# Hybrid attention and HGRN transformer block with gated FFN and embedding gate

A Trainium2 kernel in Tile, and a series of changes to it. Each change is traced through the code, then its result is given.

The kernel streams each weight matrix in 256-row chunks of 512 columns through `load_w`, and `split_w` divides every chunk into an F32R part `hi` and a remainder `lo`. For each chunk `mm` issues TensorE matmuls of the split features with the split weights into `gemm` tiles, one PSUM bank per token half, and the last chunk of a block calls its `evac` and then its `done`, if it has one (the first block queues both). Most other work (feature transposes, norms, attention, the HGRN scan) is cut into stages on `hi_q` and `lo_q`; a trip of the main loop moves one stage, if any is queued, to `pend` and runs it after the trip's matmuls, while `ensure` runs stages early until the next chunk's features are in `ready`. SBUF regions `r0` to `r18` are single-slot tags that different phases reuse, and tracked dependencies order the engines. The last gate block keeps its split weights in regions and runs half 0 in the main loop and half 1 in a closing loop.

## The inputs

The reference program's inputs, by name, type and shape:

~~~text
x: float32 [1, 256, 2048]
p: float32 [1, 1, 256, 256]
norm_mix: float32 [1, 2048]
w_in: float32 [1, 2048, 11264]
hgrn_norm: float32 [1, 1024]
w_proj_a: float32 [1, 1024, 2048]
w_proj_b: float32 [1, 1024, 2048]
w_out: float32 [1, 2048, 2048]
norm_ffn: float32 [1, 2048]
w_gate_up: float32 [1, 2048, 11264]
w_down: float32 [1, 5632, 2048]
w_ple: float32 [1, 256, 2048]
w_ple_gate: float32 [1, 2048, 2048]
rel_bias: float32 [32, 8]
hgrn_lb_logits: float32 [2, 1024]
norm_final: float32 [2048]
~~~

## The kernel

This version passes the check below.

~~~python
import math
from collections import deque
from contextlib import ExitStack
import numpy as np
import concourse.bass as bass
import concourse.tile as tile
from concourse import mybir
from concourse._compat import with_exitstack
from concourse.masks import make_identity
F32 = mybir.dt.float32
F32R = mybir.dt.float32r
AF = mybir.ActivationFunctionType
OP = mybir.AluOpType
AX = mybir.AxisListType
P = 128
D = 2048
SEQ = 256
HEADS = 8
D_FF = 5632
EPS = 1e-6
NBUCKET = 32
EXACT = 16
MAX_DIST = 128
NEG = -1.0e30
def bucket_onehot():
    n = np.arange(SEQ)[::-1]
    large = EXACT + np.floor(np.log(np.maximum(n, EXACT) / EXACT) / math.log(MAX_DIST / EXACT)
                             * (NBUCKET - EXACT) + 1e-9).astype(np.int64)
    b = np.where(n < EXACT, n, np.minimum(large, NBUCKET - 1))
    return (np.arange(NBUCKET)[:, None] == b[None, :]).astype(np.float32)
@with_exitstack
def hybrid_block_kernel(ctx: ExitStack, tc: tile.TileContext, x, p, norm_mix, w_in, hgrn_norm, w_proj_a,
                        w_proj_b, w_out, norm_ffn, w_gate_up, w_down, w_ple, w_ple_gate, rel_bias,
                        lb_logits, norm_final, onehot, out):
    nc = tc.nc
    RAW, SPL, WARM = 5, 3, 8
    ahead = SPL - 1
    consts = ctx.enter_context(tc.tile_pool(name="consts", bufs=1))
    regs = ctx.enter_context(tc.tile_pool(name="regs", bufs=1))
    wpool = ctx.enter_context(tc.tile_pool(name="wpool", bufs=1))
    dram = ctx.enter_context(tc.tile_pool(name="dram", bufs=1, space=bass.MemoryType.DRAM))
    pg = ctx.enter_context(tc.tile_pool(name="pg", bufs=4, space=bass.MemoryType.PSUM))
    pt = ctx.enter_context(tc.tile_pool(name="pt", bufs=2, space=bass.MemoryType.PSUM))
    pa = ctx.enter_context(tc.tile_pool(name="pa", bufs=2, space=bass.MemoryType.PSUM))
    ctx.enter_context(tc.manual_schedule())
    def region(i, shape, dtype=F32):
        return regs.tile(shape, dtype, tag=f"r{i}", name=f"r{i}")
    def tok_tile(i):
        return region(i, [P, 2, 1024])
    def feat_tile(i):
        return region(i, [P, 4, 2, SEQ], F32R)
    def flat(w):
        return w.rearrange("a k n -> (a k) n") if len(w.shape) == 3 else w
    w_in, w_proj_a, w_proj_b, w_out, w_gate_up, w_down, w_ple, w_ple_gate = map(
        flat, (w_in, w_proj_a, w_proj_b, w_out, w_gate_up, w_down, w_ple, w_ple_gate))
    xd = x.rearrange("b (h p) d -> p (b h) d", p=P)
    pd = p.rearrange("a b (h p) d -> p (a b h) d", p=P)
    od = out.rearrange("b (h p) d -> p (b h) d", p=P)
    def rows(v):
        if len(v.shape) == 1:
            return v.rearrange("(r c) -> r c", c=P)
        return v.rearrange("a (r c) -> (a r) c", c=P)
    blocks = []
    def block(w, col, feats, evac, done=None, keep=None):
        blocks.append(dict(w=w, col=col, feats=feats, evac=evac, done=done, keep=keep))
    chunks = []
    nop = lambda: None
    pend, hi_q, lo_q = deque(), deque(), deque()
    ready = set()
    def load_w(i):
        b, c = chunks[i]
        t = wpool.tile([P, 2, 512], F32, tag="raw", name="raw", bufs=RAW)
        b["raw"][c] = t
        w = b["w"]
        nc.sync.dma_start(t, w[c * 256:(c + 1) * 256, b["col"]:b["col"] + 512].rearrange(
            "(k p) n -> p k n", p=P))
    def split_w(i, pieces=1):
        b, c = chunks[i]
        raw = b["raw"].pop(c)
        if b["keep"]:
            hl = regs.tile([P, 2, 2, 512], F32R, tag="r%d" % b["keep"][c], name="wkeep")
            hi, lo = hl[:, 0], hl[:, 1]
        else:
            hi = wpool.tile([P, 2, 512], F32R, tag="whi", name="whi", bufs=SPL)
            lo = wpool.tile([P, 2, 512], F32R, tag="wlo", name="wlo", bufs=SPL)
        n = 2 // pieces
        for k in range(0, 2, n):
            ks = slice(k, k + n)
            nc.scalar.copy(hi[:, ks], raw[:, ks])
            nc.vector.tensor_tensor(out=lo[:, ks], in0=raw[:, ks], in1=hi[:, ks].bitcast(F32), op=OP.subtract)
        b["hl"][c] = (hi, lo)
    def ensure(i):
        if i >= len(chunks):
            return
        b, c = chunks[i]
        for kt in (2 * c, 2 * c + 1):
            key = b["feats"][0], kt
            while key not in ready:
                (pend or hi_q or lo_q).popleft()()
    def mm(b, c, halves, first=None):
        hi, lo = b["hl"][c]
        if c == 0:
            b.setdefault("ps", {}).update({half: pg.tile([P, 512], F32, name="gemm") for half in halves})
        last = 2 * c + 2 == b["nk"]
        todo = [(half, k, n) for half in halves for k in range(2) for n in range(4)]
        if c == 0:
            todo.sort(key=lambda e: (e[1], e[2] == 2, e[0]))
        begun, left = set(), {half: 8 for half in halves}
        for half, k, n in todo:
            t, j = b["feats"][1](2 * c + k)
            s = slice(half * P, half * P + P)
            x = t[:, j, int(n in (1,3)), s]
            w = (hi, hi, lo, lo)[n][:, k, :]
            left[half] -= 1
            nc.tensor.matmul(b["ps"][half], lhsT=x, rhs=w, start=c == 0 and half not in begun,
                             stop=last and not left[half])
            begun.add(half)
        if last:
            pss = [(half, b["ps"].pop(half)) for half in halves]
            if b is blocks[0]:
                hi_q.append(lambda: (b["evac"](pss), b["done"](halves)))
                return
            b["evac"](pss)
            if b["done"]:
                b["done"](halves)
    ident = consts.tile([P, P], F32, name="ident")
    small = lambda n, name: consts.tile([P, n], F32, name=name)
    def to_feat(name, kt0, src, dst, gain=None, n=4, j0=0):
        def stage(s):
            def go():
                ps = pt.tile([P, 2, SEQ], F32, name="tp")
                for k in range(2):
                    for half in range(2):
                        nc.tensor.transpose(ps[:, k, half * P:half * P + P], src(2 * s + k, half), ident)
                split_x(ps, dst(), j0 + 2 * s, gain and gain(2 * s), gain and gain(2 * s + 1))
                ready.add((name, kt0 + 2 * s))
                ready.add((name, kt0 + 2 * s + 1))
            return go
        return [stage(s) for s in range(n // 2)]
    def by_kt(t):
        return t.rearrange("p a n -> p (a n)").rearrange("p (k t) -> p k t", t=SEQ)
    def turn(src, tz):
        st = {}
        def first():
            st["t"], st["z"] = tz()
            for half in range(2):
                nc.vector.transpose(st["t"][:, half, :], src()[:, half, :])
        def move(i):
            def go():
                t = st["t"][32 * i:32 * i + 32].rearrange("p a (k c) -> p a k c", c=P)
                z = st["z"].rearrange("p k (a c) -> p a k c", a=2)
                for j in range(4):
                    nc.scalar.copy(z[32 * j:32 * j + 32, :, :, 32 * i:32 * i + 32],
                                   t[:, :, :, 32 * j:32 * j + 32])
            return go
        return [first] + [move(i) for i in range(4)]
    def to_feat2(name, kt0, src, tz, dst, gain=None):
        st = {}
        def keep():
            st["z"] = tz()
            return st["z"]
        def split(s):
            def go():
                split_x(st["z"][1][:, 2 * s:2 * s + 2, :], dst(), 2 * s, gain and gain(2 * s),
                        gain and gain(2 * s + 1))
                ready.update(((name, kt0 + 2 * s), (name, kt0 + 2 * s + 1)))
            return go
        return turn(src, keep) + [split(0), split(1)]
    def split_x(ps, d, j, g0=None, g1=None):
        if g0 is None:
            nc.scalar.copy(d[:, j:j + 2, 0, :], ps)
            nc.vector.tensor_tensor(out=d[:, j:j + 2, 1, :], in0=ps, in1=d[:, j:j + 2, 0, :].bitcast(F32),
                                    op=OP.subtract)
            return
        for k, g in enumerate((g0, g1)):
            nc.scalar.activation(d[:, j + k, 0, :], ps[:, k, :], AF.Copy, scale=g)
            nc.vector.scalar_tensor_tensor(d[:, j + k, 1, :], ps[:, k, :], g, d[:, j + k, 0, :].bitcast(F32),
                                           op0=OP.mult, op1=OP.subtract)
    def rstd(r, ss, count, n):
        v, t = small(n, "rs_v%d" % n), small(n, "rs_t%d" % n)
        nc.vector.tensor_scalar(v, ss, 1.0 / count, EPS, op0=OP.mult, op1=OP.add)
        nc.scalar.activation(t, v, AF.Sqrt)
        nc.vector.reciprocal(r, t)
        if n == 1:
            nc.vector.scalar_tensor_tensor(t, r, r, v, op0=OP.mult, op1=OP.mult)
        else:
            nc.vector.tensor_tensor(out=t, in0=r, in1=r, op=OP.mult)
            nc.vector.tensor_tensor(out=t, in0=t, in1=v, op=OP.mult)
        nc.vector.tensor_scalar(t, t, -0.5, 1.5, op0=OP.mult, op1=OP.add)
        nc.vector.tensor_tensor(out=r, in0=r, in1=t, op=OP.mult)
    junk = consts.tile([P, 512], F32, name="junk")
    junk2 = regs.tile([P, 512], F32, tag="pf", name="junk2")
    def sumsq(src, acc, dve=False):
        if dve:
            nc.vector.scalar_tensor_tensor(junk2, src, 1.0, src, op0=OP.mult, op1=OP.mult, accum_out=acc)
        else:
            nc.scalar.activation(junk, src, AF.Square, accum_out=acc)
    def norm_r(r, ssb, n=2):
        s = small(n, "ss_%d" % n)
        nc.vector.tensor_reduce(s, ssb, axis=AX.X, op=OP.add)
        rstd(r, s, D, n)
    ss = [consts.tile([P, 2, 4], F32, name=f"ssq_{i}") for i in range(3)]
    r1, r2, r3 = (small(2, f"r_{i}") for i in range(3))
    T = {}
    vrow = consts.tile([40, P], F32, name="vrow")
    vec = consts.tile([P, 40], F32, name="vec")
    lbt = consts.tile([P, 4, 8], F32, name="lbt")
    rb = consts.tile([NBUCKET, HEADS], F32, name="rb")
    G_FFN, G_HGRN, LB = 0, 16, 24
    col = lambda base, j: vec[:, base + j:base + j + 1]
    lb_col = lambda h: lbt[:, 0, h:h + 1]
    oml_col = lambda h: lbt[:, 1, h:h + 1]
    tok = {}
    def dest(key, reg, c):
        def get():
            if key not in tok:
                tok[key] = region(reg, [P, 2, 2, 512])
            return tok[key]
        return lambda half: get()[:, c, half, :]
    def by_head(key, h, half):
        return tok[key][:, h // 4, half, (h % 4) * P:(h % 4) * P + P]
    def head_t(key, h):
        return tok[key][:, h // 4].rearrange("p a n -> p (a n)")[:, (h % 4) * SEQ:(h % 4) * SEQ + SEQ]
    def turn_block(key, c):
        def tz():
            return regs.tile([P, 2, 512], F32, tag="r17", name="turn"), by_kt(tok[key][:, c])
        return turn(lambda: tok[key][:, c], tz)
    def evac_scaled(d):
        def go(pss):
            for half, ps in pss:
                if half == 0:
                    nc.scalar.activation(d(half), ps, AF.Copy, scale=r1[:, 0:1])
                else:
                    nc.vector.tensor_scalar(d(half), ps, r1[:, 1:2], None, op0=OP.mult)
        return go
    def evac_act(d, fn):
        def go(pss):
            for half, ps in pss:
                nc.scalar.activation(d(half), ps, fn, scale=r1[:, half:half + 1])
        return go
    hT = {}
    def feats(name, store):
        return (name, lambda kt: (store[kt // 4], kt % 4))
    fh = feats("h", hT)
    names = [("q", 8, 0), ("k", 9, 1024), ("v", 10, 2048), ("qb", 13, 3072), ("ib", 14, 5120),
             ("fb", 11, 4096), ("gb", 12, 6144)]
    for nm, reg, c0 in names:
        for c in range(2):
            d = dest(nm, reg, c)
            fn = {"fb": AF.Sigmoid, "gb": AF.Silu}.get(nm)
            done = None
            if nm in ("q", "k", "qb", "fb"):
                def done(halves, nm=nm, c=c):
                    hi_q.extend(turn_block(nm, c))
                    if nm == "fb" and c:
                        hi_q.append(lambda: lo_q.extend(hgrn()))
            if nm == "v" and c == 1:
                done = lambda halves: lo_q.extend(attention())
            block(w_in, c0 + c * 512, fh, evac_act(d, fn) if fn else evac_scaled(d), done)
    def before_gates():
        while not tok.get("attn_done"):
            (pend or lo_q).popleft()()
    for g, base in ((0, 7168), (1, 9216)):
        for c in range(4):
            d = dest(("sig", g, c // 2), 15 + 2 * g + c // 2, c % 2)
            ev = evac_act(d, AF.Sigmoid)
            if g == 0 and c == 0:
                def ev0(pss, ev=ev):
                    before_gates()
                    ev(pss)
                block(w_in, base, fh, ev0)
            else:
                block(w_in, base + c * 512, fh, ev)
    sig = lambda g, c, half: tok["sig", g, c // 2][:, c % 2, half, :]
    yF, mF, x2F, x3F, aF = {}, {}, {}, {}, {}
    lazy = lambda store, b, reg: (lambda: store[b] if b in store else store.setdefault(b, feat_tile(reg)))
    def ev_pa(c):
        def go(pss):
            for half, ps in pss:
                s = sig(0, c, half)
                nc.vector.tensor_tensor(out=s, in0=ps, in1=s, op=OP.mult)
        return go
    def ev_pb(c):
        def go(pss):
            for half, ps in pss:
                s, a = sig(1, c, half), sig(0, c, half)
                nc.vector.tensor_tensor(out=s, in0=ps, in1=s, op=OP.mult)
                nc.vector.tensor_tensor(out=a, in0=a, in1=s, op=OP.add)
        return go
    def reload_x(i):
        def go():
            tok["x", i] = t = tok_tile(15 + i)
            for half in range(2):
                nc.gpsimd.dma_start(t[:, half, :], xd[:, half, i * 1024:(i + 1) * 1024])
        return go
    def mixed(c):
        def go(halves):
            if c < 3:
                a, b = (tok["sig", g, c // 2][:, c % 2] for g in range(2))
                hi_q.extend(to_feat2("mix", 4 * c, lambda: a, lambda: (b, by_kt(a)), lazy(mF, c, c)))
            else:
                hi_q.extend(to_feat("mix", 4 * c, lambda k, half: sig(0, c, half)[:, k * P:k * P + P],
                                    lazy(mF, c, c)))
            if c % 2:
                hi_q.append(reload_x(c // 2))
        return go
    for c in range(4):
        block(w_proj_a, c * 512, ("ya", lambda kt: (yF[kt // 4], kt % 4)), ev_pa(c))
        block(w_proj_b, c * 512, ("yb", lambda kt: (yF[2 + kt // 4], kt % 4)), ev_pb(c), mixed(c))
    xs = lambda c, half: tok["x", c // 2][:, half, (c % 2) * 512:(c % 2) * 512 + 512]
    x_both = lambda c: tok["x", c // 2][:, :, (c % 2) * 512:(c % 2) * 512 + 512]
    def two(c):
        def tz():
            t = regs.tile([P, 2, 2, 512], F32, tag="r%d" % (17 + c % 2), name="turn")
            return t[:, 0], by_kt(t[:, 1])
        return tz
    def residual(c, acc=None):
        def go(pss):
            for half, ps in pss:
                s = xs(c, half)
                nc.vector.tensor_tensor(out=s, in0=ps, in1=s, op=OP.add)
                if acc is not None:
                    sumsq(s, acc[:, half, c:c + 1])
        return go
    def after_out(c):
        def go(halves):
            gain = lambda k: col(G_FFN, 4 * c + k)
            if c < 3:
                hi_q.extend(to_feat2("x2", 4 * c, lambda: x_both(c), two(c), lazy(x2F, c, 4 + c), gain))
            else:
                hi_q.extend(to_feat("x2", 4 * c, lambda k, half: xs(c, half)[:, k * P:k * P + P],
                                    lazy(x2F, c, 4 + c), gain))
            if c == 3:
                hi_q.append(lambda: norm_r(r2, ss[1]))
        return go
    for c in range(4):
        block(w_out, c * 512, feats("mix", mF), residual(c, ss[1]), after_out(c))
    def ffn(j):
        st = {}
        def ev_g(pss):
            t = regs.tile([P, 2, 2, 512], F32, tag="r%d" % (17 + j % 2), name="ffn_s")
            st["s"], st["t"] = t[:, 0], t[:, 1]
            for half, ps in pss:
                nc.scalar.activation(st["s"][:, half, :], ps, AF.Silu, scale=r2[:, half:half + 1])
        def ev_u(pss):
            for half, ps in pss:
                s = st["s"][:, half, :]
                nc.vector.scalar_tensor_tensor(s, ps, r2[:, half:half + 1], s, op0=OP.mult, op1=OP.mult)
        def done(halves):
            reg = 8 + j if j < 7 else j - 7
            hi_q.extend(to_feat2("act", 4 * j, lambda: st["s"], lambda: (st["t"], by_kt(st["s"])),
                                 lazy(aF, j, reg)))
        block(w_gate_up, j * 512, feats("x2", x2F), ev_g)
        block(w_gate_up, D_FF + j * 512, feats("x2", x2F), ev_u, done)
    for j in range(D_FF // 512):
        ffn(j)
    def after_down(c):
        def go(halves):
            if c < 3:
                hi_q.extend(to_feat2("x3", 4 * c, lambda: x_both(c), two(c), lazy(x3F, c, 4 + c)))
            else:
                hi_q.extend(to_feat("x3", 4 * c, lambda k, half: xs(c, half)[:, k * P:k * P + P],
                                    lazy(x3F, c, 4 + c)))
            if c == 3:
                hi_q.append(load_final)
        return go
    def load_p():
        t = junk.rearrange("p (a n) -> p a n", a=2)
        nc.gpsimd.dma_start(t, pd)
        T["p"] = regs.tile([P, 2, 2, SEQ], F32R, tag="pf", name="pfeat")
        hi_q.extend(to_feat("p", 0, lambda k, half: t[:, half, k * P:k * P + P], lambda: T["p"], n=2))
    def load_final():
        tok["gf"] = t = region(8, [P, D])
        nc.gpsimd.dma_start(t, bass.AP(tensor=norm_final.tensor, offset=norm_final.offset,
                                       ap=[[0, P], [1, D]]))
    for c in range(4):
        def dn(halves, c=c):
            if c == 0:
                hi_q.append(load_p)
            after_down(c)(halves)
        block(w_down, c * 512, feats("act", aF), residual(c), dn)
    def final(c):
        st = {}
        cs = slice(c * 512, c * 512 + 512)
        def ev_p(pss):
            t = regs.tile([P, 2, 2, 512], F32, tag=("r9", "r10", "r17", "r18")[c], name="ple")
            st["u"], st["g"] = t[:, 0], t[:, 1]
            for half, ps in pss:
                nc.scalar.copy(st["u"][:, half, :], ps)
        def ev_g(pss):
            for half, ps in pss:
                nc.scalar.activation(st["g"][:, half, :], ps, AF.Sigmoid)
            if c == 3:
                nc.scalar.activation(rs_warm, rs_warm, AF.Sqrt)
            for half, ps in pss:
                g, u, s = st["g"][:, half, :], st["u"][:, half, :], xs(c, half)
                nc.vector.tensor_tensor(out=g, in0=g, in1=u, op=OP.mult)
                nc.vector.tensor_tensor(out=s, in0=s, in1=g, op=OP.add)
                sumsq(s, ss[2][:, half, c:c + 1])
        def gain(half):
            def go():
                s = xs(c, half)
                nc.vector.tensor_tensor(out=s, in0=s, in1=tok["gf"][:, cs], op=OP.mult)
            return go
        def scaled(half):
            def go():
                r = r3[:, half:half + 1]
                s = xs(c, half)
                if c == 3:
                    nc.vector.scalar_tensor_tensor(s, s, r, tok["gf"][:, cs], op0=OP.mult, op1=OP.mult)
                elif c:
                    nc.vector.tensor_scalar(s, s, r, None, op0=OP.mult)
                else:
                    nc.scalar.activation(s, s, AF.Copy, scale=r)
                nc.sync.dma_start(od[:, half, cs], s)
            return go
        def done(halves):
            if c < 3:
                tail.extend(gain(half) for half in range(2))
                tails.append(scaled)
                return
            half = halves[0]
            rows_r = [lambda: norm_r(r3[:, half:half + 1], ss[2][:, half:half + 1, :], 1)]
            todo = rows_r + [scaled(half)] + [f(half) for f in tails]
            if half == 0:
                hi_q.extend(tail)
                hi_q.extend(todo)
            else:
                while hi_q:
                    hi_q.popleft()()
                for f in todo:
                    f()
        block(w_ple, c * 512, ("p", lambda kt: (T["p"], kt)), ev_p)
        block(w_ple_gate, c * 512, feats("x3", x3F), ev_g, done,
              keep=(0, 1, 2, 3, 11, 12, 13, 14) if c == 3 else None)
    tail, tails = [], []
    rs_warm = small(1, "rs_warm")
    nc.gpsimd.memset(rs_warm, 1.0)
    for c in range(4):
        final(c)
    for b in blocks:
        b["nk"] = b["w"].shape[0] // P
        b["raw"], b["hl"] = {}, {}
        chunks.extend((b, c) for c in range(b["nk"] // 2))
    def attention():
        scale = 1.0 / math.sqrt(P)
        S = {}
        def head(h):
            def s2():
                ps = pa.tile([P, 512], F32, name="aux")
                qT, kT = head_t("q", h), head_t("k", h)
                nc.tensor.matmul(ps[:, 0:128], lhsT=qT[:, 0:P], rhs=kT[:, 0:P], start=True, stop=True)
                nc.tensor.matmul(ps[:, 128:384], lhsT=qT[:, P:], rhs=kT, start=True, stop=True)
                S["s"] = s = regs.tile([P, 384], F32, tag="r18", name="probs")
                m, z = S["mz"][:, 0, :], S["mz"][:, 1, :]
                G = tok["G"][:, h, :]
                cut = (slice(0, 128), slice(128, 384))
                nc.vector.scalar_tensor_tensor(s[:, cut[0]], ps[:, cut[0]], scale, G[:, 128:256],
                                               op0=OP.mult, op1=OP.add)
                nc.vector.scalar_tensor_tensor(s[:, cut[1]], ps[:, cut[1]], scale, G,
                                               op0=OP.mult, op1=OP.add)
                for i in range(2):
                    nc.vector.tensor_reduce(m[:, i:i + 1], s[:, cut[i]], axis=AX.X, op=OP.max, negate=True)
                for i in range(2):
                    nc.scalar.activation(s[:, cut[i]], s[:, cut[i]], AF.Exp, bias=m[:, i:i + 1],
                                         accum_out=z[:, i:i + 1])
                nc.vector.reciprocal(z, z)
                for i in range(2):
                    nc.vector.tensor_scalar(s[:, cut[i]], s[:, cut[i]], z[:, i:i + 1], None, op0=OP.mult)
            def s3():
                t = regs.tile([P, 2, 384], F32, tag="r16", name="pT")
                S["t"], S["pT"] = t[:, 0, :], t[:, 1, :]
                nc.vector.transpose(S["t"], S["s"])
            def move(i):
                def go():
                    t, z = (S[n].rearrange("p (b c) -> p b c", c=P) for n in ("t", "pT"))
                    for j in range(4):
                        zs, ts = z[32 * j:32 * j + 32, :, 32 * i:32 * i + 32], t[32 * i:32 * i + 32, :, 32 * j:32 * j + 32]
                        nc.scalar.copy(zs, ts) if i % 2 else nc.vector.tensor_copy(zs, ts)
                return go
            def s4():
                ps = pa.tile([P, 512], F32, name="aux")
                t = S["pT"]
                nc.tensor.matmul(ps[:, 0:P], lhsT=by_head("v", h, 0), rhs=t[:, 0:P], start=True, stop=True)
                nc.tensor.matmul(ps[:, P:256], lhsT=by_head("v", h, 0), rhs=t[:, P:256], start=True, stop=False)
                nc.tensor.matmul(ps[:, P:256], lhsT=by_head("v", h, 1), rhs=t[:, 256:384], start=False, stop=True)
                d = lazy(yF, h // 4, 4 + h // 4)()
                nc.scalar.copy(d[:, h % 4, 0, :], ps[:, 0:256])
                nc.vector.tensor_tensor(out=d[:, h % 4, 1, :], in0=ps[:, 0:256],
                                        in1=d[:, h % 4, 0, :].bitcast(F32), op=OP.subtract)
                ready.add(("ya", h))
                if h == HEADS - 1:
                    tok["attn_done"] = True
            return [s2, s3, lambda: (move(0)(), move(1)()), lambda: (move(2)(), move(3)()), s4]
        def begin():
            S["mz"] = consts.tile([P, 2, 2], F32, name="mz")
        L = [begin]
        for h in range(HEADS):
            L += head(h)
        return L
    def hgrn():
        W2 = HEADS * SEQ
        S = {}
        big = lambda reg: region(reg, [P, HEADS, SEQ])
        fl = lambda t: t.rearrange("p h t -> p (h t)")
        L = []
        def f_stage(g):
            def go():
                if g == 0:
                    S["F"], S["K"] = big(8), big(10)
                for h in (2 * g, 2 * g + 1):
                    nc.vector.tensor_scalar(S["F"][:, h, :], head_t("fb", h), oml_col(h), lb_col(h),
                                            op0=OP.mult, op1=OP.add)
                hs = slice(2 * g, 2 * g + 2)
                nc.vector.tensor_scalar(S["K"][:, hs, :], S["F"][:, hs, :], -1.0, 1.0,
                                        op0=OP.mult, op1=OP.add)
            return go
        L += [f_stage(g) for g in range(4)] + [lambda: mask_stage()]
        def ln_stage(g):
            def go():
                v = S["F"][:, 4 * g:4 * g + 4, :]
                nc.scalar.activation(v, v, AF.Ln)
            return go
        L += [ln_stage(0), ln_stage(1)]
        def scan_stage(g):
            def go():
                if g == 0:
                    S["m"] = m = region(9, [P, 2 * SEQ])
                    nc.gpsimd.memset(m, 1.0)
                    nc.gpsimd.memset(m.rearrange("p (c t) -> p c t", t=64)[:, :, 0:1], 0.0)
                    S["b"] = big(11)
                hs = slice(2 * g, 2 * g + 2)
                nc.vector.tensor_tensor_scan(fl(S["b"][:, hs, :]), S["m"], fl(S["F"][:, hs, :]), 0.0,
                                             op0=OP.mult, op1=OP.add)
            return go
        L += [scan_stage(g) for g in range(4)]
        def e_stage(g):
            def go():
                if g == 0:
                    S["E"], S["dec"] = big(8), consts.tile([P, HEADS, 4], F32, name="dec")
                hs = slice(4 * g, 4 * g + 4)
                nc.scalar.activation(S["E"][:, hs, :], S["b"][:, hs, :], AF.Exp)
                nc.vector.tensor_copy(S["dec"][:, hs, :],
                                      S["E"][:, hs, :].rearrange("p h (c t) -> p h c t", t=64)[:, :, :, 63])
            return go
        def q_stage(g):
            def go():
                if g == 0:
                    S["q"] = big(9)
                hs = slice(2 * g, 2 * g + 2)
                qb = tok["qb"][:, g // 2, g % 2, :].rearrange("p (h t) -> p h t", t=SEQ)
                nc.vector.tensor_tensor(out=S["q"][:, hs, :], in0=qb, in1=S["E"][:, hs, :], op=OP.mult)
            return go
        def kd_stage(g):
            def go():
                if g == 0:
                    S["E2"], S["kd"] = big(8), big(13)
                hs = slice(4 * g, 4 * g + 4)
                e = S["E2"][:, hs, :]
                nc.scalar.activation(e, S["b"][:, hs, :], AF.Exp, scale=-1.0)
                nc.vector.tensor_tensor(out=S["kd"][:, hs, :], in0=S["K"][:, hs, :], in1=e, op=OP.mult)
            return go
        def ke_stage(g):
            def go():
                if g == 0:
                    S["E3"] = big(8)
                hs = slice(4 * g, 4 * g + 4)
                e, b, k = S["E3"][:, hs, :], S["b"][:, hs, :], S["K"][:, hs, :]
                c4 = lambda t: t.rearrange("p h (c t) -> p (h c) t", t=64)
                last = c4(b)[:, :, 63:64].to_broadcast([P, 16, 64])
                nc.vector.tensor_tensor(out=c4(e), in0=last, in1=c4(b), op=OP.subtract)
                nc.scalar.activation(e, e, AF.Exp)
                nc.vector.tensor_tensor(out=k, in0=k, in1=e, op=OP.mult)
            return go
        L += [e_stage(0), e_stage(1)] + [q_stage(g) for g in range(4)]
        L += [kd_stage(0), kd_stage(1), nop, ke_stage(0), nop, ke_stage(1), nop]
        def k2_stage():
            S["k2"] = region(11, [P, HEADS, P])
            S["keq"] = tok_tile(8)
            S["q2"] = S["keq"][:, 1, :].rearrange("p (h t) -> p h t", t=P)
            dec = lambda c: S["dec"][:, :, c:c + 1].to_broadcast([P, HEADS, 64])
            nc.vector.tensor_tensor(out=S["k2"][:, :, 0:64], in0=S["K"][:, :, 0:64], in1=dec(1), op=OP.mult)
            nc.vector.tensor_copy(S["k2"][:, :, 64:], S["K"][:, :, 64:P])
            nc.vector.tensor_tensor(out=S["q2"][:, :, 64:], in0=S["q"][:, :, 192:], in1=dec(2), op=OP.mult)
            nc.vector.tensor_copy(S["q2"][:, :, 0:64], S["q"][:, :, P:192])
        def kt_stage(g):
            def go():
                ps = pt.tile([P, 4, P], F32, name="tp")
                for i in range(4):
                    nc.tensor.transpose(ps[:, i, :], S["k2"][:, 4 * g + i, :], ident)
                nc.scalar.copy(S["keq"][:, 0, 512 * g:512 * g + 512], ps.rearrange("p h d -> p (h d)"))
            return go
        L += [k2_stage, nop] + [kt_stage(g) for g in range(2)]
        def a_stage(h):
            def go():
                hs = slice(h * P, h * P + P)
                ps = pa.tile([P, 512], F32, name="aux")
                for c in range(4):
                    pair, j = divmod(c, 2)
                    cs, rs = slice(c * 64, c * 64 + 64), slice(j * 64, j * 64 + 64)
                    nc.tensor.matmul(ps[rs, c * 64:c * 64 + 64], lhsT=S["kd"][:, h, cs],
                                     rhs=S["q"][:, h, cs], start=True, stop=True)
                    if j:
                        nc.tensor.matmul(ps[0:64, c * 64:c * 64 + 64], lhsT=S["K"][:, h, c * 64 - 64:c * 64],
                                         rhs=S["q"][:, h, cs], start=True, stop=True)
                nc.tensor.matmul(ps[:, 256:384], lhsT=S["keq"][:, 0, hs], rhs=by_head("ib", h, 0),
                                 start=True, stop=True)
                aT, st = S["aT"][:, h % 2], S["st"][:, h % 2]
                pair2 = lambda t: t.rearrange("p (c t) -> p c t", t=P)
                for rs, ts in ((slice(0, 64), slice(0, P)), (slice(64, P), slice(64, P))):
                    m = S["mask"][rs, ts]
                    n = m.shape[1]
                    nc.vector.tensor_tensor(out=aT[rs, :, ts], in0=pair2(ps[:, 0:256])[rs, :, ts],
                                            in1=m[:, None, :].to_broadcast([64, 2, n]), op=OP.mult)
                nc.scalar.copy(st, ps[:, 256:384])
            return go
        def o_stage(h):
            def go():
                if h == 0:
                    S["o"] = tok_tile(11)
                hs = slice(h * P, h * P + P)
                ps = pa.tile([P, 512], F32, name="aux")
                for pair in range(2):
                    nc.tensor.matmul(ps[:, pair * P:pair * P + P], lhsT=S["aT"][:, h % 2, pair, :],
                                     rhs=by_head("ib", h, pair), start=True, stop=pair == 0)
                nc.tensor.matmul(ps[:, P:256], lhsT=S["q2"][:, h, :], rhs=S["st"][:, h % 2],
                                 start=False, stop=True)
                nc.scalar.copy(S["o"][:, :, hs], ps[:, 0:256].rearrange("p (a d) -> p a d", a=2))
            return go
        def mask_stage():
            t = regs.tile([P, 896], F32, tag="pf", name="chunk_tmp")
            S["mask"] = m = t[:, 0:P]
            nc.gpsimd.memset(m, 1.0)
            nc.gpsimd.affine_select(out=m, in_=m, pattern=[[1, P]], compare_op=OP.is_ge, fill=0.0,
                                    base=0, channel_multiplier=-1)
            S["aT"] = t[:, P:640].rearrange("p (b c t) -> p b c t", b=2, t=P)
            S["st"] = t[:, 640:896].rearrange("p (b v) -> p b v", b=2)
            nc.gpsimd.memset(S["aT"][64:, :, :, 0:64], 0.0)
        for h in range(HEADS):
            L.append(a_stage(h))
            if h:
                L.append(o_stage(h - 1))
        L.append(o_stage(HEADS - 1))
        def sq_stage(half):
            def go():
                if half == 0:
                    S["sq"] = tok_tile(13)
                    S["ss"] = consts.tile([P, 16], F32, name="hss")
                    S["r"] = consts.tile([P, 16], F32, name="hr")
                nc.scalar.activation(S["sq"][:, half, :], S["o"][:, half, :], AF.Square)
                nc.vector.tensor_reduce(S["ss"][:, 8 * half:8 * half + 8],
                                        S["sq"][:, half, :].rearrange("p (h d) -> p h d", d=P),
                                        axis=AX.X, op=OP.add)
            return go
        def y_stage(g):
            def go():
                for i in range(4):
                    half, h = divmod(4 * g + i, 8)
                    hs = slice(h * P, h * P + P)
                    o = S["o"][:, half, hs]
                    nc.vector.scalar_tensor_tensor(o, o, S["r"][:, 8 * half + h:8 * half + h + 1],
                                                   by_head("gb", h, half), op0=OP.mult, op1=OP.mult)
            return go
        L += [sq_stage(0), sq_stage(1), lambda: rstd(S["r"], S["ss"], P, 16)]
        L += [y_stage(g) for g in range(4)]
        def yb(b):
            def tz():
                t = region(10, [P, 2, 2, 512])
                return t[:, 0], by_kt(t[:, 1])
            return to_feat2("yb", 4 * b, lambda: S["o"][:, :, 512 * b:512 * b + 512], tz,
                            lazy(yF, 2 + b, 6 + b), lambda k: col(G_HGRN, 4 * b + k))
        L += yb(0) + yb(1)
        return L
    nc.vector.memset(junk, 0.0)
    zero = junk.bitcast(mybir.dt.bfloat16)[:, 0:512]
    mixrow = consts.tile([16, P], F32, name="mixrow")
    mixcol = consts.tile([P, 16], F32, name="mixcol")
    nc.scalar.dma_start(mixrow, rows(norm_mix))
    for i in range(2):
        tok["x0", i] = tok_tile(15 + i)
    x0 = lambda c, half: tok["x0", c // 4][:, half, (c % 4) * 256:(c % 4) * 256 + 256]
    for c in range(8):
        nc.sync.dma_start(tok["x0", c // 4][:, :, (c % 4) * 256:(c % 4) * 256 + 256],
                          xd[:, :, c * 256:c * 256 + 256])
        if c < RAW:
            load_w(c)
    make_identity(nc, ident)
    nc.gpsimd.dma_start(vrow[0:16, :], rows(norm_ffn))
    nc.gpsimd.dma_start(vrow[16:24, :], rows(hgrn_norm))
    nc.gpsimd.dma_start(vrow[24:40, :], rows(lb_logits))
    nc.gpsimd.dma_start(rb, rel_bias)
    oh_u = regs.tile([NBUCKET, 640], F32, tag="r18", name="onehot")
    oh, u = oh_u[:, 0:SEQ], oh_u[0:HEADS, SEQ:640]
    nc.gpsimd.dma_start(oh, onehot)
    nc.scalar.activation(rs_warm, rs_warm, AF.Square)
    warm = pa.tile([P, 512], F32, name="aux")
    for i in range(WARM):
        nc.tensor.matmul(warm, lhsT=zero[:, 0:P], rhs=zero, start=True, stop=True)
    ps = pa.tile([P, 512], F32, name="aux")
    nc.tensor.transpose(ps[:, 0:16], mixrow, ident[0:16, 0:16])
    nc.vector.tensor_copy(mixcol, ps[:, 0:16])
    def vec_stage():
        ps = pa.tile([P, 512], F32, name="aux")
        nc.tensor.transpose(ps[:, 0:40], vrow, ident[0:40, 0:40])
        nc.vector.tensor_copy(vec, ps[:, 0:40])
    def sq(c):
        def go():
            for half in range(2):
                sumsq(tok["x0", c // 2][:, half, (c % 2) * 512:(c % 2) * 512 + 512], ss[0][:, half, c:c + 1],
                      half)
        return go
    for c in range(8):
        hi_q.extend(to_feat("h", 2 * c, lambda k, half, c=c: x0(c, half)[:, k * P:k * P + P],
                            lazy(hT, c // 2, c // 2), n=2, j0=2 * (c % 2),
                            gain=lambda k, c=c: mixcol[:, 2 * c + k:2 * c + k + 1]))
    hi_q.extend(sq(c) for c in range(4))
    hi_q.append(lambda: norm_r(r1, ss[0]))
    lo_q.append(vec_stage)
    def lb_stage():
        a, b = vec[:, LB:LB + 8], vec[:, LB + 8:LB + 16]
        m, e0, e1 = lbt[:, 3, :], lbt[:, 0, :], lbt[:, 1, :]
        nc.vector.tensor_tensor(out=m, in0=a, in1=b, op=OP.max)
        nc.vector.tensor_tensor(out=e0, in0=a, in1=m, op=OP.subtract)
        nc.vector.tensor_tensor(out=e1, in0=b, in1=m, op=OP.subtract)
        nc.scalar.activation(lbt[:, 0:2, :], lbt[:, 0:2, :], AF.Exp)
        nc.vector.tensor_tensor(out=m, in0=e0, in1=e1, op=OP.add)
        nc.vector.reciprocal(m, m)
        nc.vector.tensor_tensor(out=e0, in0=e0, in1=m, op=OP.mult)
        nc.vector.tensor_scalar(e1, e0, -1.0, 1.0, op0=OP.mult, op1=OP.add)
    lo_q.append(lb_stage)
    def bias_stage():
        ps = pa.tile([P, 512], F32, name="aux")
        nc.tensor.matmul(ps[0:HEADS, 0:SEQ], lhsT=rb, rhs=oh, start=True, stop=True)
        nc.vector.memset(u[:, SEQ:], NEG)
        nc.vector.tensor_copy(u[:, 0:SEQ], ps[0:HEADS, 0:SEQ])
        T["skew"] = sk = dram.tile([HEADS, P * 385], F32, name="skew")
        nc.gpsimd.dma_start(sk.rearrange("h (q m) -> h q m", m=385)[:, :, 0:384],
                            u[:, None, :].to_broadcast([HEADS, P, 384]))
    def g_stage():
        sk = T["skew"][:, :]
        tok["G"] = g = region(15, [P, HEADS, SEQ])
        nc.gpsimd.dma_start(g, bass.AP(tensor=sk.tensor, offset=sk.offset + P - 1,
                                       ap=[[384, P], [P * 385, HEADS], [1, SEQ]]))
    lo_q.extend([bias_stage, g_stage])
    loaded = RAW
    split_w(0, 2)
    ensure(0)
    split_w(1)
    ensure(1)
    done = 2
    def split_next():
        nonlocal done, loaded
        split_w(done)
        done += 1
        if loaded < len(chunks):
            load_w(loaded)
            loaded += 1
    for i in range(len(chunks)):
        b, c = chunks[i]
        while done < len(chunks) and done <= i + ahead:
            split_next()
        if done < len(chunks) and chunks[done][0]["keep"] and done <= i + 6:
            split_next()
        ensure(i + 1)
        q = hi_q or lo_q
        if q:
            pend.append(q.popleft())
        mm(b, c, (0,) if b["keep"] else (0, 1))
        if pend:
            pend.popleft()()
    for c in range(b["nk"] // 2):
        for _ in range(1 if c < 4 else 3):
            if hi_q:
                hi_q.popleft()()
        mm(b, c, (1,))
_INS = ['x', 'p', 'norm_mix', 'w_in', 'hgrn_norm', 'w_proj_a', 'w_proj_b', 'w_out', 'norm_ffn', 'w_gate_up',
        'w_down', 'w_ple', 'w_ple_gate', 'rel_bias', 'hgrn_lb_logits', 'norm_final']
_OUTS = [((1, 256, 2048), 'float32')]
def kernel(**inputs):
    import numpy as _np
    import concourse.bacc as _bacc
    import concourse.tile as _tile
    from concourse import mybir as _mybir
    from concourse.bass_utils import run_bass_kernel_spmd as _run
    nc = _bacc.Bacc("TRN2", target_bir_lowering=False, num_devices=1)
    arrays, args = {}, []
    values = {name: _np.ascontiguousarray(inputs[name]) for name in _INS}
    values['onehot'] = bucket_onehot()
    for name, a in values.items():
        arrays[f"in_{name}_dram"] = a
        args.append(nc.dram_tensor(f"in_{name}_dram", a.shape, _mybir.dt.from_np(a.dtype), kind="ExternalInput").ap())
    for i, (shape, dtype) in enumerate(_OUTS):
        dt = _mybir.dt.from_np(_np.dtype(dtype))
        args.append(nc.dram_tensor(f"out_{i}_dram", shape, dt, kind="ExternalOutput").ap())
    with _tile.TileContext(nc) as tc:
        hybrid_block_kernel(tc, *args)
    r = _run(nc, [arrays], core_ids=[0])
    got = tuple(r.results[0][f"out_{i}_dram"] for i in range(len(_OUTS)))
    return got[0]
~~~

## The check

Each version is built for the chip and then run in the instruction-level simulator with its race detector on. The run must end, and the outputs must be finite and agree with the reference within bounds. A version can fail by a data race (a PSUM bank conflict among them), a semaphore race, a deadlock, NaN or inf, wrong values, a read of memory that it has not written, or a refusal by the build. The simulator fills memory that was never written with NaN and refuses most reads of bytes that still belong to an earlier tile. Tile gives a tile its slot at its first write; tiles of one tag take their slots in the order in which the code first writes them, while other ready work may be reordered; a deadlock over slots is found when the kernel is built.

## Change 1, to the kernel above

~~~diff
--- before.py
+++ after.py
@@ -61,8 +61,8 @@
             return v.rearrange("(r c) -> r c", c=P)
         return v.rearrange("a (r c) -> (a r) c", c=P)
     blocks = []
-    def block(w, col, feats, evac, done=None, keep=None):
-        blocks.append(dict(w=w, col=col, feats=feats, evac=evac, done=done, keep=keep))
+    def block(w, col, feats, evac, done=None, keep=None, part=None):
+        blocks.append(dict(w=w, col=col, feats=feats, evac=evac, done=done, keep=keep, part=part))
     chunks = []
     nop = lambda: None
     pend, hi_q, lo_q = deque(), deque(), deque()
@@ -97,28 +97,31 @@
             key = b["feats"][0], kt
             while key not in ready:
                 (pend or hi_q or lo_q).popleft()()
-    def mm(b, c, halves, first=None):
+    def mm(b, c, halves, cols=slice(0, 512)):
         hi, lo = b["hl"][c]
         if c == 0:
             b.setdefault("ps", {}).update({half: pg.tile([P, 512], F32, name="gemm") for half in halves})
         last = 2 * c + 2 == b["nk"]
-        todo = [(half, k, n) for half in halves for k in range(2) for n in range(4)]
+        todo = [(half, k, n) for half in halves for k in range(2) for n in range(3)]
         if c == 0:
             todo.sort(key=lambda e: (e[1], e[2] == 2, e[0]))
-        begun, left = set(), {half: 8 for half in halves}
+        begun, left = set(), {half: 6 for half in halves}
         for half, k, n in todo:
             t, j = b["feats"][1](2 * c + k)
             s = slice(half * P, half * P + P)
-            x = t[:, j, int(n in (1,3)), s]
-            w = (hi, hi, lo, lo)[n][:, k, :]
+            x = t[:, j, n == 1, s]
+            w = (hi, hi, lo)[n][:, k, cols]
             left[half] -= 1
-            nc.tensor.matmul(b["ps"][half], lhsT=x, rhs=w, start=c == 0 and half not in begun,
+            nc.tensor.matmul(b["ps"][half][:, cols], lhsT=x, rhs=w, start=c == 0 and half not in begun,
                              stop=last and not left[half])
             begun.add(half)
         if last:
             pss = [(half, b["ps"].pop(half)) for half in halves]
             if b is blocks[0]:
                 hi_q.append(lambda: (b["evac"](pss), b["done"](halves)))
+                return
+            if cols.stop - cols.start < 512:
+                b["part"](pss, cols)
                 return
             b["evac"](pss)
             if b["done"]:
@@ -390,13 +393,27 @@
         def ev_g(pss):
             for half, ps in pss:
                 nc.scalar.activation(st["g"][:, half, :], ps, AF.Sigmoid)
-            if c == 3:
-                nc.scalar.activation(rs_warm, rs_warm, AF.Sqrt)
             for half, ps in pss:
                 g, u, s = st["g"][:, half, :], st["u"][:, half, :], xs(c, half)
                 nc.vector.tensor_tensor(out=g, in0=g, in1=u, op=OP.mult)
                 nc.vector.tensor_tensor(out=s, in0=s, in1=g, op=OP.add)
                 sumsq(s, ss[2][:, half, c:c + 1])
+        def ev_part(pss, cols):
+            (half, ps), = pss
+            i = cols.start // 256
+            g, u, s = st["g"][:, half, cols], st["u"][:, half, cols], xs(c, half)[:, cols]
+            nc.scalar.activation(g, ps[:, cols], AF.Sigmoid)
+            if i:
+                nc.scalar.activation(rs_warm, rs_warm, AF.Sqrt)
+            nc.vector.tensor_tensor(out=g, in0=g, in1=u, op=OP.mult)
+            nc.vector.tensor_tensor(out=s, in0=s, in1=g, op=OP.add)
+            nc.vector.scalar_tensor_tensor(g, s, 1.0, s, op0=OP.mult, op1=OP.mult, accum_out=sq4[:, 3 + i:4 + i])
+            if not i:
+                nc.vector.tensor_copy(sq4[:, 0:3], ss[2][:, half, 0:3])
+                return
+            norm_r(r3[:, half:half + 1], sq4, 1)
+            for f in (tails[2], scaled, tails[1], tails[0]):
+                f(half)()
         def gain(half):
             def go():
                 s = xs(c, half)
@@ -420,20 +437,14 @@
                 tails.append(scaled)
                 return
             half = halves[0]
-            rows_r = [lambda: norm_r(r3[:, half:half + 1], ss[2][:, half:half + 1, :], 1)]
-            todo = rows_r + [scaled(half)] + [f(half) for f in tails]
-            if half == 0:
-                hi_q.extend(tail)
-                hi_q.extend(todo)
-            else:
-                while hi_q:
-                    hi_q.popleft()()
-                for f in todo:
-                    f()
+            hi_q.extend(tail)
+            hi_q.append(lambda: norm_r(r3[:, half:half + 1], ss[2][:, half, :], 1))
+            hi_q.extend([scaled(half)] + [f(half) for f in tails])
         block(w_ple, c * 512, ("p", lambda kt: (T["p"], kt)), ev_p)
         block(w_ple_gate, c * 512, feats("x3", x3F), ev_g, done,
-              keep=(0, 1, 2, 3, 11, 12, 13, 14) if c == 3 else None)
+              keep=(0, 1, 2, 3, 11, 12, 13, 14) if c == 3 else None, part=ev_part)
     tail, tails = [], []
+    sq4 = small(5, "sq4")
     rs_warm = small(1, "rs_warm")
     nc.gpsimd.memset(rs_warm, 1.0)
     for c in range(4):
~~~

The change drops the `lo`·`lo` product from `mm`, gives `mm` a column range and a `part` evacuation, adds `ev_part`, and makes the last gate block's `done` queue its norm and scaling stages. Two things are to be checked: whether every stage that `done` puts on `hi_q` for either half is run before the kernel ends, and whether `t[:, j, n == 1, s]` selects the intended plane.

In the last gate block `done` runs once per half. For half 0 the main loop's last `mm` leaves eleven stages on `hi_q`: six gains from `tail`, one `norm_r`, `scaled(0)` and three from `tails`. The closing loop has eight trips, since `nk` is 16, and its pops stand before `mm(b, c, (1,))`: one in each of trips 0–3, three in each of trips 4–7. The eleven stages are gone by trip 6.

Trip 7 finds the queue empty, and only then does `mm(b, 7, (1,))` reach `last`, call `ev_g` and call `done((1,))`. The eleven stages queued there come after the final pop. They hold every `nc.sync.dma_start(od[:, half, cs], s)` for half 1, so rows 128–255 of `out` stay unwritten and read as NaN. The second `hi_q.extend(tail)` would also repeat the six gains, but it sits behind the same final pop.

For the plane, `n == 1` is a Python `bool`, an integer 0 or 1: plane 0 serves `n` 0 and 2, and plane 1, the `lo` part, serves `n` 1.

Verdict: it produces NaN or inf.

Result: the version produced NaN or inf.

~~~text
output 0 (1, 256, 2048): relative error nan (under 2e-2 is asked for); farthest at (0, 128, 0): nan for -0.15558987855911255; 262144 of 524288 elements are not finite
~~~

## Change 2, to the kernel above

~~~diff
--- before.py
+++ after.py
@@ -324,12 +324,8 @@
         return go
     def after_out(c):
         def go(halves):
-            gain = lambda k: col(G_FFN, 4 * c + k)
-            if c < 3:
-                hi_q.extend(to_feat2("x2", 4 * c, lambda: x_both(c), two(c), lazy(x2F, c, 4 + c), gain))
-            else:
-                hi_q.extend(to_feat("x2", 4 * c, lambda k, half: xs(c, half)[:, k * P:k * P + P],
-                                    lazy(x2F, c, 4 + c), gain))
+            hi_q.extend(to_feat("x2", 4 * c, lambda k, half: xs(c, half)[:, k * P:k * P + P],
+                                lazy(x2F, c, 4 + c), gain=lambda k: col(G_FFN, 4 * c + k)))
             if c == 3:
                 hi_q.append(lambda: norm_r(r2, ss[1]))
         return go
@@ -338,8 +334,7 @@
     def ffn(j):
         st = {}
         def ev_g(pss):
-            t = regs.tile([P, 2, 2, 512], F32, tag="r%d" % (17 + j % 2), name="ffn_s")
-            st["s"], st["t"] = t[:, 0], t[:, 1]
+            st["s"] = regs.tile([P, 2, 512], F32, tag="r%d" % (17 + j % 2), name="ffn_s")
             for half, ps in pss:
                 nc.scalar.activation(st["s"][:, half, :], ps, AF.Silu, scale=r2[:, half:half + 1])
         def ev_u(pss):
@@ -348,8 +343,8 @@
                 nc.vector.scalar_tensor_tensor(s, ps, r2[:, half:half + 1], s, op0=OP.mult, op1=OP.mult)
         def done(halves):
             reg = 8 + j if j < 7 else j - 7
-            hi_q.extend(to_feat2("act", 4 * j, lambda: st["s"], lambda: (st["t"], by_kt(st["s"])),
-                                 lazy(aF, j, reg)))
+            hi_q.extend(to_feat("act", 4 * j, lambda k, half: st["s"][:, half, k * P:k * P + P],
+                                lazy(aF, j, reg)))
         block(w_gate_up, j * 512, feats("x2", x2F), ev_g)
         block(w_gate_up, D_FF + j * 512, feats("x2", x2F), ev_u, done)
     for j in range(D_FF // 512):
~~~

The change makes the `x2` and `act` features with `to_feat`, through TensorE transposes into PSUM, in place of `to_feat2`, and shrinks `ffn_s` to `[P, 2, 512]`. Two things are to be checked: whether every transpose of `st["s"]` is issued before a later `ffn_s` tile takes its `r17` or `r18` slot, and whether each `x2` tile pairs with its own `G_FFN` gain column.

The two stages that `done` queues for `st["s"]` hold its eight transposes. Each trip moves one `hi_q` stage to `pend` and runs it after `mm`, so they run in trips 0 and 1 of the next block. The next `ffn_s` of the same tag is written by `ev_g` of `ffn(j + 2)`, at the end of a gate block, an up block and another gate block: 24 trips after `done`. For `j` 9 and 10 the next writers are the turn tiles of `x3`, queued after at least one `w_down` block of 22 chunks. Every read of `st["s"]` is thus issued ahead of the slot's next first write.

In `after_out(c)` the name `c` is the call's own parameter. Stage `s` transposes columns `(2 * s + k) * P` of `xs(c, half)` and passes `gain(2 * s)` and `gain(2 * s + 1)`, that is `vec` columns `4 * c + 2 * s` and the next. `vrow[0:16, :]` holds `norm_ffn` in rows of 128, so column `kt` of `vec` carries the gains of feature tile `kt`, one per partition, and each tile meets its own.

Verdict: it passes the check.

Result: the version passed the check.

## Change 3, to the kernel above

~~~diff
--- before.py
+++ after.py
@@ -663,13 +663,9 @@
             return go
         L += [sq_stage(0), sq_stage(1), lambda: rstd(S["r"], S["ss"], P, 16)]
         L += [y_stage(g) for g in range(4)]
-        def yb(b):
-            def tz():
-                t = region(10, [P, 2, 2, 512])
-                return t[:, 0], by_kt(t[:, 1])
-            return to_feat2("yb", 4 * b, lambda: S["o"][:, :, 512 * b:512 * b + 512], tz,
-                            lazy(yF, 2 + b, 6 + b), lambda k: col(G_HGRN, 4 * b + k))
-        L += yb(0) + yb(1)
+        for b in range(2):
+            L += to_feat("yb", 4 * b, lambda k, half, b=b: S["o"][:, half, (4 * b + k) * P:(4 * b + k) * P + P],
+                         lazy(yF, 2 + b, 6 + b), gain=lambda k, b=b: col(G_HGRN, 4 * b + k))
         return L
     nc.vector.memset(junk, 0.0)
     zero = junk.bitcast(mybir.dt.bfloat16)[:, 0:512]
@@ -689,8 +685,7 @@
     nc.gpsimd.dma_start(vrow[16:24, :], rows(hgrn_norm))
     nc.gpsimd.dma_start(vrow[24:40, :], rows(lb_logits))
     nc.gpsimd.dma_start(rb, rel_bias)
-    oh_u = regs.tile([NBUCKET, 640], F32, tag="r18", name="onehot")
-    oh, u = oh_u[:, 0:SEQ], oh_u[0:HEADS, SEQ:640]
+    oh = regs.tile([NBUCKET, SEQ], F32, tag="r18", name="onehot")
     nc.gpsimd.dma_start(oh, onehot)
     nc.scalar.activation(rs_warm, rs_warm, AF.Square)
     warm = pa.tile([P, 512], F32, name="aux")
@@ -703,6 +698,7 @@
         ps = pa.tile([P, 512], F32, name="aux")
         nc.tensor.transpose(ps[:, 0:40], vrow, ident[0:40, 0:40])
         nc.vector.tensor_copy(vec, ps[:, 0:40])
+    nop = lambda: None
     def sq(c):
         def go():
             for half in range(2):
@@ -731,6 +727,7 @@
     def bias_stage():
         ps = pa.tile([P, 512], F32, name="aux")
         nc.tensor.matmul(ps[0:HEADS, 0:SEQ], lhsT=rb, rhs=oh, start=True, stop=True)
+        u = regs.tile([HEADS, 384], F32, tag="r17", name="u")
         nc.vector.memset(u[:, SEQ:], NEG)
         nc.vector.tensor_copy(u[:, 0:SEQ], ps[0:HEADS, 0:SEQ])
         T["skew"] = sk = dram.tile([HEADS, P * 385], F32, name="skew")
~~~

The change builds the `yb` features with `to_feat` instead of `to_feat2`, moves `u` from the `onehot` tile into its own `r17` tile, and assigns `nop` again. Two things are to be checked: whether `u` and the `turn` tiles hold the `r17` slot without overlapping in use, and whether each `yb` stage takes the `S["o"]` columns and `G_HGRN` gain of its own `kt`.

`bias_stage` is third on `lo_q`, and a trip picks its stage from `lo_q` only while `hi_q` is empty. Two of the thirteen initial `hi_q` stages run before the loop and eleven in trips 0–10. Block 0's queued evacuation runs in trip 11 and the two five-stage `q` turns in trips 12–21. `vec_stage` and `lb_stage` take trips 22 and 23, the first `k` turn trips 24–28, and `bias_stage` trip 29. The second `k` block ends at trip 31, so its turn starts at 32. `u` is made, filled and read by the `skew` DMA inside `bias_stage`, between two complete turns, so no turn tile is accessed while `u` owns `r17`.

Each `yb` lambda binds `b=b`. Stage `s` reads `S["o"]` columns from `(4 * b + 2 * s + k) * P`, 128 wide, and adds kt `4 * b + 2 * s` and the next to `ready`. It takes the gains `col(G_HGRN, 4 * b + 2 * s)` and its neighbour. `vrow[16:24, :]` holds `hgrn_norm` in rows of 128, so data, gain and destination `yF[2 + b]` share one `kt`.

Verdict: it passes the check.

Result: the version passed the check.

## Change 4, to the kernel above

~~~diff
--- before.py
+++ after.py
@@ -61,8 +61,8 @@
             return v.rearrange("(r c) -> r c", c=P)
         return v.rearrange("a (r c) -> (a r) c", c=P)
     blocks = []
-    def block(w, col, feats, evac, done=None, keep=None):
-        blocks.append(dict(w=w, col=col, feats=feats, evac=evac, done=done, keep=keep))
+    def block(w, col, feats, evac, done=None, keep=None, part=None):
+        blocks.append(dict(w=w, col=col, feats=feats, evac=evac, done=done, keep=keep, part=part))
     chunks = []
     nop = lambda: None
     pend, hi_q, lo_q = deque(), deque(), deque()
@@ -97,22 +97,22 @@
             key = b["feats"][0], kt
             while key not in ready:
                 (pend or hi_q or lo_q).popleft()()
-    def mm(b, c, halves, first=None):
+    def mm(b, c, halves, cols=slice(0, 512)):
         hi, lo = b["hl"][c]
         if c == 0:
             b.setdefault("ps", {}).update({half: pg.tile([P, 512], F32, name="gemm") for half in halves})
         last = 2 * c + 2 == b["nk"]
-        todo = [(half, k, n) for half in halves for k in range(2) for n in range(4)]
+        todo = [(half, k, n) for half in halves for k in range(2) for n in range(3)]
         if c == 0:
             todo.sort(key=lambda e: (e[1], e[2] == 2, e[0]))
-        begun, left = set(), {half: 8 for half in halves}
+        begun, left = set(), {half: 6 for half in halves}
         for half, k, n in todo:
             t, j = b["feats"][1](2 * c + k)
             s = slice(half * P, half * P + P)
-            x = t[:, j, int(n in (1,3)), s]
-            w = (hi, hi, lo, lo)[n][:, k, :]
+            x = t[:, j, n == 1, s]
+            w = (hi, hi, lo)[n][:, k, cols]
             left[half] -= 1
-            nc.tensor.matmul(b["ps"][half], lhsT=x, rhs=w, start=c == 0 and half not in begun,
+            nc.tensor.matmul(b["ps"][half][:, cols], lhsT=x, rhs=w, start=c == 0 and half not in begun,
                              stop=last and not left[half])
             begun.add(half)
         if last:
@@ -390,13 +390,27 @@
         def ev_g(pss):
             for half, ps in pss:
                 nc.scalar.activation(st["g"][:, half, :], ps, AF.Sigmoid)
-            if c == 3:
-                nc.scalar.activation(rs_warm, rs_warm, AF.Sqrt)
             for half, ps in pss:
                 g, u, s = st["g"][:, half, :], st["u"][:, half, :], xs(c, half)
                 nc.vector.tensor_tensor(out=g, in0=g, in1=u, op=OP.mult)
                 nc.vector.tensor_tensor(out=s, in0=s, in1=g, op=OP.add)
                 sumsq(s, ss[2][:, half, c:c + 1])
+        def ev_part(pss, cols):
+            (half, ps), = pss
+            i = cols.start // 256
+            g, u, s = st["g"][:, half, cols], st["u"][:, half, cols], xs(c, half)[:, cols]
+            nc.scalar.activation(g, ps[:, cols], AF.Sigmoid)
+            if i:
+                nc.scalar.activation(rs_warm, rs_warm, AF.Sqrt)
+            nc.vector.tensor_tensor(out=g, in0=g, in1=u, op=OP.mult)
+            nc.vector.tensor_tensor(out=s, in0=s, in1=g, op=OP.add)
+            nc.vector.scalar_tensor_tensor(g, s, 1.0, s, op0=OP.mult, op1=OP.mult, accum_out=sq4[:, 3 + i:4 + i])
+            if not i:
+                nc.vector.tensor_copy(sq4[:, 0:3], ss[2][:, half, 0:3])
+                return
+            norm_r(r3[:, half:half + 1], sq4, 1)
+            for f in (tails[2], scaled, tails[1], tails[0]):
+                f(half)()
         def gain(half):
             def go():
                 s = xs(c, half)
@@ -420,20 +434,14 @@
                 tails.append(scaled)
                 return
             half = halves[0]
-            rows_r = [lambda: norm_r(r3[:, half:half + 1], ss[2][:, half:half + 1, :], 1)]
-            todo = rows_r + [scaled(half)] + [f(half) for f in tails]
-            if half == 0:
-                hi_q.extend(tail)
-                hi_q.extend(todo)
-            else:
-                while hi_q:
-                    hi_q.popleft()()
-                for f in todo:
-                    f()
+            hi_q.extend(tail)
+            hi_q.append(lambda: norm_r(r3[:, half:half + 1], ss[2][:, half, :], 1))
+            hi_q.extend([scaled(half)] + [f(half) for f in tails])
         block(w_ple, c * 512, ("p", lambda kt: (T["p"], kt)), ev_p)
         block(w_ple_gate, c * 512, feats("x3", x3F), ev_g, done,
-              keep=(0, 1, 2, 3, 11, 12, 13, 14) if c == 3 else None)
+              keep=(0, 1, 2, 3, 11, 12, 13, 14) if c == 3 else None, part=ev_part)
     tail, tails = [], []
+    sq4 = small(5, "sq4")
     rs_warm = small(1, "rs_warm")
     nc.gpsimd.memset(rs_warm, 1.0)
     for c in range(4):
@@ -768,11 +776,12 @@
         mm(b, c, (0,) if b["keep"] else (0, 1))
         if pend:
             pend.popleft()()
-    for c in range(b["nk"] // 2):
-        for _ in range(1 if c < 4 else 3):
-            if hi_q:
-                hi_q.popleft()()
-        mm(b, c, (1,))
+    for cols in (slice(0, 256), slice(256, 512)):
+        for c in range(b["nk"] // 2):
+            for _ in range(1 if cols.start == 0 else 2):
+                if hi_q:
+                    hi_q.popleft()()
+            mm(b, c, (1,), cols)
 _INS = ['x', 'p', 'norm_mix', 'w_in', 'hgrn_norm', 'w_proj_a', 'w_proj_b', 'w_out', 'norm_ffn', 'w_gate_up',
         'w_down', 'w_ple', 'w_ple_gate', 'rel_bias', 'hgrn_lb_logits', 'norm_final']
 _OUTS = [((1, 256, 2048), 'float32')]
~~~

The change drops the `lo`·`lo` product, adds `cols` to `mm` and `ev_part` to `final`, and runs the last block's second half as two 256-column passes. Two things are to be checked: whether each pass's evacuation reads only those columns of its `gemm` tile that its matmuls wrote, and whether each column of `xs(3, 1)` is gated, scaled and stored exactly once.

When `c` is 0 in the pass `slice(0, 256)`, `mm` makes a new `[P, 512]` `gemm` tile for half 1. The pass's 8 × 6 = 48 matmuls all write `b["ps"][half][:, cols]`, columns 0–255, which is 1 KiB of the 2 KiB bank. At `c` 7 `last` holds, and `mm` goes on to `b["evac"](pss)` whatever `cols` is, so `ev_g` runs although `ev_part` is stored under `part`.

`ev_g` issues `nc.scalar.activation(st["g"][:, half, :], ps, AF.Sigmoid)` over all 512 columns. The four slots of `pg` have all served earlier blocks, so columns 256–511 still belong to an earlier `gemm` tile, and the simulator refuses this read. A chip would take the sigmoid of stale sums.

Columns of `xs(3, 1)` meet a second fault: `ev_g` ends both passes, so each column would be gated and added twice, and `done` would queue the gains, scaling and stores again. The refused read comes first, because it produces the `g` that the first of those additions consumes.

Verdict: it reads memory that it has not written, or goes out of bounds.

Result: the version read memory that it had not written, or went out of bounds.

~~~text
RuntimeError: Attempt to read data for psum tensor gemm_11537 (id: 189) accessed memory that's potentially conflicting with
  - gemm_11291 (line 103, id: 185)
~~~

## Change 5, to the kernel above

~~~diff
--- before.py
+++ after.py
@@ -102,15 +102,15 @@
         if c == 0:
             b.setdefault("ps", {}).update({half: pg.tile([P, 512], F32, name="gemm") for half in halves})
         last = 2 * c + 2 == b["nk"]
-        todo = [(half, k, n) for half in halves for k in range(2) for n in range(4)]
+        todo = [(half, k, n) for half in halves for k in range(2) for n in range(3)]
         if c == 0:
             todo.sort(key=lambda e: (e[1], e[2] == 2, e[0]))
-        begun, left = set(), {half: 8 for half in halves}
+        begun, left = set(), {half: 6 for half in halves}
         for half, k, n in todo:
             t, j = b["feats"][1](2 * c + k)
             s = slice(half * P, half * P + P)
-            x = t[:, j, int(n in (1,3)), s]
-            w = (hi, hi, lo, lo)[n][:, k, :]
+            x = t[:, j, n == 1, s]
+            w = (hi, hi, lo)[n][:, k, :]
             left[half] -= 1
             nc.tensor.matmul(b["ps"][half], lhsT=x, rhs=w, start=c == 0 and half not in begun,
                              stop=last and not left[half])
~~~

The change reduces each k-tile's matmuls in `mm` from four to three by leaving out the product of the two `lo` parts, and indexes the feature plane with `n == 1`. Two things are to be checked: whether `t[:, j, n == 1, s]` yields the plane that an integer index would, and whether `left` and `begun` place `stop` and `start` on the last and first matmul of each half.

`split_x` writes the F32R part of feature tile `j` to `d[:, j, 0, :]` and the remainder to `d[:, j, 1, :]`. `n == 1` is a Python `bool`, an integer 0 or 1, so `n` 0 and 2 read plane 0 and `n` 1 reads plane 1, as `int(n in (1,3))` gives for these values. The three products are hi·hi, lo·hi and hi·lo. The one left out multiplies two rounding remainders, a second-order term, while both first-order corrections stay.

`todo` now has 2 × 3 = 6 entries per half and `left` starts at 6. It is decremented before each matmul, so it is 0 exactly at the half's sixth, where `stop` is set if `last` holds. With `c` 0 the sort only reorders; the half's first entry finds it absent from `begun` and sets `start`. The `w_ple` block, where `nk` is 2, has both ends in one chunk and still gets one of each. Each half owns a 2 KiB bank, the zero region that the Trainium skill's page "PSUM — Partial Sum Buffer" gives, so one half's `start` leaves the other's sums alone.

Verdict: it passes the check.

Result: the version passed the check.

## Change 6, on top of change 5

~~~diff
--- before.py
+++ after.py
@@ -118,7 +118,7 @@
         if last:
             pss = [(half, b["ps"].pop(half)) for half in halves]
             if b is blocks[0]:
-                hi_q.append(lambda: (b["evac"](pss), b["done"](halves)))
+                hi_q.append(lambda: b["evac"](pss))
                 return
             b["evac"](pss)
             if b["done"]:
~~~

The change makes the queued closure for `blocks[0]` call only `b["evac"](pss)`, where it also called `b["done"](halves)`. Two things are to be checked: whether `tok["q"][:, 0]` has the layout that `head_t("q", h)` assumes when `s2` reads heads 0 to 3, and whether the queued evacuation runs after `norm_r` has written `r1` and before its `gemm` slots are reused.

Block 0 is `q` with `c` 0, heads 0 to 3. Its `evac` writes `tok["q"][:, 0, half, :]` with the token on the partition and 512 feature columns per half. The step that turns this into feature-major form is `hi_q.extend(turn_block(nm, c))`, inside `done`, and the shortened closure calls only `evac`. `head_t("q", h)` flattens the two halves to 1024 columns and takes 256 of them as one head's tokens, with features on the partitions. For head 0 it gets features 0–255 of tokens 0–127.

`s2` hands this as `lhsT` with a `kT` that was turned, since the `k` blocks call `done` directly. The contraction pairs tokens of `q` with features of `k`, so the scores of four of eight heads are finite but unrelated to q·k.

The queue order itself holds. The closure follows `sq(2)`, `sq(3)` and `norm_r` on `hi_q` and runs in trip 11, one trip after `r1` is issued. Blocks 0 and 1 take two of the four `gemm` slots each, and block 2 starts at trip 16. The output carries the four wrong heads.

Verdict: it gives wrong values.

Result: the version gave wrong values.

~~~text
output 0 (1, 256, 2048): relative error 8.608e-02 (under 2e-2 is asked for); farthest at (0, 9, 1231): 0.1384354829788208 for 0.9122411608695984
~~~

## Change 7, to the kernel above

~~~diff
--- before.py
+++ after.py
@@ -118,7 +118,7 @@
         if last:
             pss = [(half, b["ps"].pop(half)) for half in halves]
             if b is blocks[0]:
-                hi_q.append(lambda: (b["evac"](pss), b["done"](halves)))
+                hi_q.append(lambda: b["evac"](pss))
                 return
             b["evac"](pss)
             if b["done"]:
~~~

The change shortens the closure that `mm` queues for the first block, so that it runs `b["evac"](pss)` without `b["done"](halves)`. Two things are to be checked: whether the queued evacuation follows the write of `r1` and precedes any reuse of its `gemm` slots, and whether the first four heads of `tok["q"]` are in the layout that `s2` takes through `head_t`.

Two of the thirteen initial `hi_q` stages run before the main loop, and `sq(1)` is the one of trip 7, where block 0's last `mm` appends the closure. `sq(2)`, `sq(3)` and `norm_r(r1, ss[0])` take trips 8–10, and the closure runs in trip 11, so `r1` is written ahead of its read. Block 0 holds two of the four `gemm` slots, block 1 takes the other two at trip 8, and block 2 needs a slot at trip 16. The evacuation is in time.

The closure now leaves `tok["q"][:, 0]` as `evac_scaled` stored it: token on the partition, 512 feature columns for each half. `done` held `hi_q.extend(turn_block(nm, c))`, which makes it feature-major. `head_t("q", h)` assumes that form: 256 token columns per head, features on partitions. Head 1 instead receives columns 256–511 of tokens 0–127, which are features of heads 2 and 3.

`s2` multiplies it as `lhsT` with a correctly turned `kT`, so token indices are contracted against feature indices. Heads 0–3 get finite but wrong scores, which softmax, `yF` and `w_proj_a` carry to the output.

Verdict: it gives wrong values.

Result: the version gave wrong values.

~~~text
output 0 (1, 256, 2048): relative error 8.608e-02 (under 2e-2 is asked for); farthest at (0, 9, 1231): 0.13843543827533722 for 0.9122411608695984
~~~
